# A change to a kernel

A Trainium2 kernel in Tile. Each change is traced through the code before it is run; then its result is given, and at the end why.

## The inputs

From the reference program:

~~~python
D_MODEL = 1024
BATCH = 1
SEQ = 512
DEPTH = 2
DEC_BATCH = 1
DEC_SEQ = 512
PAST_LEN = 128
RET_WIDTH = D_MODEL // 2
RET_HEADS = 4
RET_HEAD_DIM = RET_WIDTH // RET_HEADS
HY_WIDTH = D_MODEL // 4
POOL_WIDTH = D_MODEL // 4
POOL_GROUPS = 4
POOL_GROUP_DIM = POOL_WIDTH // POOL_GROUPS
POOL_WINDOWS = (2, 4, 8, 16)
IN_WIDTH = 4 * RET_WIDTH + 3 * HY_WIDTH + POOL_WIDTH
CHUNK = 128
ROPE_THETA = 10000.0
HY_ORDER = 2
HY_EMB_BANDS = 16
HY_EMB_DIM = 1 + 2 * HY_EMB_BANDS
HY_FILTER_HIDDEN = 64
HY_MIN_DECAY = math.log(1e-2) / 1.5
HY_MAX_DECAY = math.log(1e-2) / 0.3
D_FF = 2816
PLE_DIM = 256
EPS = 1e-6
kernel_name = "hybrid_retention_hyena_pool_encoder"
~~~

The reference program's inputs, by name, type and shape:

~~~text
x_prompt: float32 [1, 512, 1024]
x_sample: float32 [1, 512, 1024]
p_prompt: float32 [2, 1, 512, 256]
p_sample: float32 [2, 1, 512, 256]
norm_mix: float32 [2, 1024]
w_in: float32 [2, 1024, 3072]
ret_decay_fwd: float32 [2, 4]
ret_decay_bwd: float32 [2, 4]
ret_gn: float32 [2, 512]
hy_short_conv: float32 [2, 3, 768]
hy_w1: float32 [2, 33, 64]
hy_b1: float32 [2, 64]
hy_freq: float32 [2, 64]
hy_w2: float32 [2, 64, 64]
hy_b2: float32 [2, 64]
hy_w3: float32 [2, 64, 1024]
hy_bias: float32 [2, 2, 256]
pool_w: float32 [2, 4, 64, 64]
pool_scale: float32 [2, 256]
w_out: float32 [2, 1024, 1024]
norm_ffn: float32 [2, 1024]
ffn_w_up: float32 [2, 1024, 5632]
ffn_conv: float32 [2, 3, 2816]
ffn_w_down: float32 [2, 2816, 1024]
ple_w: float32 [2, 256, 1024]
ple_gate_w: float32 [2, 1024, 1024]
ple_norm: float32 [2, 1024]
norm_final: float32 [1024]
~~~

## The kernel

This version passes the check below. Parts that the changes do not touch are left out, as marked.

~~~python
from contextlib import ExitStack
import numpy as np
import concourse.bass as bass
import concourse.tile as tile
from concourse import mybir
from concourse._compat import with_exitstack
F32 = mybir.dt.float32
F16 = mybir.dt.float16
I32 = mybir.dt.int32
ACTF = mybir.ActivationFunctionType
ALU = mybir.AluOpType
PSUM = bass.MemoryType.PSUM
DRAM = bass.MemoryType.DRAM
T = 512
DM = 1024
NB = DM // 128
DEPTH = 2
# ... lines 18 to 24 stand in the diff
QS = 8.0
PS = 8.0
# ... lines 27 to 73 stand in the diff
        return (eng or self.nc.vector).tensor_tensor(out=out, in0=in0, in1=in1, op=op)
    def ts(self, out, in0, s1, s2=None, op0=ALU.mult, op1=None, eng=None):
# ... lines 76 to 86 stand in the diff
            self.tt(lo, src, hi, ALU.subtract)
        else:
            self.stt(lo, src, scale, hi, ALU.mult, ALU.subtract)
# ... lines 90 to 115 stand in the diff
        for i, kb in enumerate(order):
            first, last = i == 0, i == len(order) - 1
            x = xs[kb]
# ... lines 119 to 122 left out
        self.nc.tensor.matmul(out, lh, rh, start=first, stop=False)
        self.nc.tensor.matmul(out, lh, rl, start=False, stop=False)
        self.nc.tensor.matmul(out, ll, rh, start=False, stop=last)
    def rsqrt(self, src, n, scale):
        st = lambda dt, nm: self.sp.tile([128, 16], dt, tag="st", name=nm)[:, :n]
        nh, y, t, sh = st(F32, "nh"), st(I32, "y"), st(F32, "t"), st(I32, "sh")
        self.ts(t, src, scale, EPS, ALU.mult, ALU.add)
        self.ts(nh, t, -0.5)
        self.ts(sh, t.bitcast(I32), 1, None, ALU.logical_shift_right)
        self.ts(y, sh, -1.0, float(0x5F3759DF), ALU.mult, ALU.add)
        yf = y.bitcast(F32)
        for _ in range(3):
            self.tt(t, yf, yf, ALU.mult)
# ... lines 136 to 184 stand in the diff
            self.ts(f[:, 84:86], v[:, V_PSC:V_PSC + 2], MIXS)
            self.ts(f[:, 86:90], v[:, V_GN:V_GN + 4], MIXS / (PS * VS))
            self.vec.append(v)
            self.hcw.append(f[:, 0:18])
            self.fcw.append(f[:, 18:84])
# ... lines 190 to 196 stand in the diff
        st = lambda nm: self.sp.tile([128, 16], F32, tag="st", name=nm)[:, :n]
        ax, y, s, z, p = st("ax"), st("yy"), st("ss"), st("zz"), st("pp")
        self.ts(ax, x, -1.0)
        self.tt(ax, ax, x, ALU.min)
        self.act(y, ax, ACTF.Exp)
        self.ts(z, y, 2.0, None, ALU.add)
        self.nc.vector.reciprocal(out=z, in_=z)
        self.tt(s, y, z, ALU.mult)
        self.tt(z, s, s, ALU.mult)
        nc_ = [2.0 / (2 * k + 1) for k in range(9)]
        self.ts(p, z, nc_[8], nc_[7], ALU.mult, ALU.add)
        for k in range(6, -1, -1):
            self.tt(p, p, z, ALU.mult)
            self.ts(p, p, nc_[k], None, ALU.add)
# ... lines 211 to 232 stand in the diff
        c1 = 6.28125
        c2 = float(np.float32(2 * np.pi - c1))
# ... lines 235 to 243 left out
    def filter_thread(self, l, ev):
        nc, io = self.nc, self.io
# ... lines 246 to 250 left out
        for o in range(2):
            w = self.g(name="w3")
            self.load(w[0:64, :], io["w3"][l][:, o * T:(o + 1) * T])
            w3.append(w)
# ... lines 255 to 279 stand in the diff
                hf = self.g([128, 2, HYW], name="hfb")
                self.tt(hf, p.rearrange("p (d c) -> p d c", d=2), decb, ALU.mult)
                if j == 0:
                    nc.vector.memset(hf[0:1, 1, :], 0.0)
# ... lines 284 to 301 stand in the diff
            for dst, X, op in ((sa, S, ALU.add), (sb, S, ALU.subtract), (da, D, ALU.add), (db, D, ALU.subtract)):
                t = self.g(name="fold")
# ... lines 304 to 307 left out
        nc.vector.tensor_copy(sa1[0:1, :], sb[0][0:1, :])
        nc.vector.tensor_copy(sb[0][0:1, :], fl(S[0])[0:1, :])
        nc.vector.tensor_copy(da[0][0:1, :], fl(D[2])[0:1, :])
# ... lines 311 to 319 stand in the diff
            kt = self.g(name="khat")
            self.tt(kt, p, rec, ALU.mult)
            if kind != "i":
                self.tt(kt, kt, bias, ALU.add, nc.gpsimd)
            if kind == "r":
                self.kr[pr] = kt
            elif kind == "n":
# ... lines 327 to 333 stand in the diff
        self.act(c, p, ACTF.Copy, scale=w[:, n + j:n + j + 1])
        self.stt(c[:, 1:T], p[:, 0:T - 1], w[:, j:j + 1], c[:, 1:T])
        self.stt(c[:, 0:T - 1], p[:, 1:T], w[:, 2 * n + j:2 * n + j + 1], c[:, 0:T - 1])
        return c
    def fold(self, c):
        ab = self.g([128, 2, 256], name="ab")
# ... lines 340 to 346 left out
        for kb in range(2):
# ... lines 348 to 357 left out
    def spectrum(self, u, o, pr):
# ... lines 359 to 361 left out
        for cs in range(2):
            ab = (par + cs) % 2
# ... lines 364 to 367 left out
        kr = self.kr[pr][:, o * HYW:(o + 1) * HYW]
        kd = self.kd[pr][:, o * HYW:(o + 1) * HYW]
        bc = lambda a: a.rearrange("p (o c) -> p o c", o=1).to_broadcast([128, 2, HYW])
        t1 = self.g([128, 2, HYW], name="t1")
        t2 = self.g([128, 2, HYW], name="t2")
# ... lines 373 to 383 left out
    def inverse(self, y, cb):
# ... lines 385 to 396 left out
        self.act(qs, p[:, 1], scale=1.0 / 512)
        out = self.g(name="yv")
        self.stt(out[:, 0:256], p[:, 0], 1.0 / 512, qs, ALU.mult, ALU.add)
        self.stt(out[:, 511:255:-1], p[:, 0], 1.0 / 512, qs, ALU.mult, ALU.subtract)
        return out
    def load_dft(self):
        self.fwd, self.inv = [], []
        for i in range(4):
            f = self.g([128, 2, 2, 256], F16, name="fwd")
            self.load(f, self.io["dft_f"][i])
            self.fwd.append(f)
        for i in range(4):
            f = self.g([128, 2, 2, 256], F16, name="inv")
            self.load(f, self.io["dft_i"][i])
            self.inv.append(f)
    def pooling(self, p, b, rc):
        nc = self.nc
        gq = nc.gpsimd
# ... lines 415 to 445 left out
    def values(self, l, hf, h, s, tp, out):
# ... lines 447 to 449 left out
        for i in range(2):
            tok = slice((tp * 2 + i) * 128, (tp * 2 + i + 1) * 128)
# ... lines 452 to 455 left out
        mu = self.sp.tile([128, 16], F32, tag="st", name="mu")[:, 0:4]
# ... lines 457 to 463 left out
    def norm_steps(self, acc, scale, out):
        nc = self.nc
        cs = self.bank(name="cs")
# ... lines 467 to 482 stand in the diff
            self.stt(t, x[m], gain[:, m:m + 1], out[0], ALU.mult, ALU.mult)
            hm = self.g([128, 2, T], F16, name="h")
# ... lines 485 to 493 stand in the diff
        self.split(out[:, 0], out[:, 1], q, self.pscale[l][:, b:b + 1])
        mix[6 + b] = out
        yield 0.86, 2.0
        ev.set()
# ... lines 498 to 513 stand in the diff
                yield evs[4:6]
            ab = []
            for cb in range(2):
                z = self.inverse(y, cb)
                if o == 0:
                    self.tt(z, z, hy[2 + cb], ALU.mult)
                    ab.append(self.fold(z))
                else:
                    mx = self.g([128, 2, T], F16, name="mixh")
# ... lines 523 to 532 stand in the diff
            kk = slice(kb * 128, (kb + 1) * 128)
            k, q = qk["k"], qk["q"]
            self.pass3(p, k[:, 0, kk], k[:, 1, kk], q[:, 0], q[:, 1], True, True)
            t = self.g(name="st")
            self.stt(t, p, PS / (QS * QS * 128.0 ** 0.5), dec[:, (3 - kb) * 128:(3 - kb) * 128 + T], ALU.mult, ALU.mult)
# ... lines 538 to 544 stand in the diff
            j = (kb % 2) * 2 + hd % 2
            self.pass3(p, vt[:, 0, j], vt[:, 1, j], pt[kb][:, 0], pt[kb][:, 1], kb == 0, kb == 3)
        sq = self.g(name="sq")
# ... lines 548 to 583 stand in the diff
                if name[0] == "v":
                    if name[2] == "0":
                        v.append([])
                        for tp in range(2):
                            self.values(l, int(name[1]), h, s, tp, v[-1])
                            yield 5.2, 0.0
# ... lines 590 to 599 stand in the diff
                elif name[:2] == "pl":
                    b = int(name[2])
                    if b == 0:
                        pw = self.g(name="poolw")
                        self.load(pw[:, 0:256], io["poolw"][l])
# ... lines 605 to 610 left out
                elif name[0] == "q":
                    qk = {"q": self.rotate(p)}
# ... lines 613 to 616 left out
                else:
# ... lines 618 to 621 left out
                    dec = self.dp.tile([128, 896], F32, tag="dec", name="dec")
                    nc.sync.dma_start(out=dec, in_=self.ddec[l, hd])
                    yield 5.15, 0.0
                    done.append(Event())
                    self.spawn(self.head_thread(l, hd, qk, v, sg, dec, mix, done[-1]))
            h = None
            yield done
            src = io["x"] if l == 0 else self.xsp
            x = []
            acc = None
            for m in range(NB):
                t = self.g(name="x")
                self.load(t, src[s, m])
                p = self._proj(l, f"o{m}", mix, s)
# ... lines 636 to 681 stand in the diff
                w = self.weight(l, f"p{m // 4}", s)[:, :, (m % 4) * 256:(m % 4 + 1) * 256]
                p = self.bank(name="pe")
# ... lines 684 to 686 left out
                acc = self.sumsq(acc, t)
                e.append(t)
                yield 1.3, 0.0
            ev = Event()
            self.spawn(self.ple_thread(e, acc, vec, ev))
            acc = None
            for m in range(NB):
# ... lines 694 to 697 left out
                if m == 0:
                    yield [ev]
                self.tt(sg, sg, e[m], ALU.mult, nc.gpsimd)
# ... lines 701 to 717 stand in the diff
            self.stt(e[m], e[m], vec[:, V_PLE + m:V_PLE + m + 1], out[0], ALU.mult, ALU.mult)
        yield 0.0, 1.0
        ev.set()
    def spawn(self, gen):
        t = Thread(gen, len(self.threads))
        t.ready = self.clock
        self.threads.append(t)
        return t
    def schedule(self, mains):
        for t in mains:
            t.main = True
        while True:
            live = [t for t in self.threads if not t.over]
# ... lines 731 to 733 left out
            for t in live:
                if t.wait is not None:
                    if any(e.time is None for e in t.wait):
                        continue
                    t.ready = max([t.ready] + [e.time for e in t.wait])
                    t.wait = None
                if t is mains[0] and not mains[1].over and self.pos[0] - self.pos[1] >= LAG:
                    continue
                able.append(t)
            now = [t for t in able if t.ready <= self.clock + 0.05]
# ... lines 744 to 750 stand in the diff
    def _proj(self, l, nm, h, s, n=8):
        p = self.bank(name=nm)
# ... lines 753 to 771 stand in the diff
        self.owner = None
    def set(self, time=None):
        self.time = Thread.now if time is None else time
class Thread:
# ... lines 776 to 781 stand in the diff
            r = next(self.gen)
        except StopIteration:
            self.over = True
            return
        if isinstance(r, list):
            self.wait = list(r)
        else:
            k.clock += r[0]
            self.ready = k.clock + r[1]
# ... lines 791 to 797 stand in the diff
    lo = (a - hi.astype(np.float64)).astype(np.float16)
    return hi, lo
def tables():
# ... lines 801 to 803 left out
    half = 64
    inv = f4(10000.0) ** (-np.arange(half, dtype=f4) / f4(half))
# ... lines 806 to 827 left out
    dec = np.exp(-(tl * deltas[None, :]).astype(np.float64)).astype(f4)[order]
# ... lines 829 to 834 left out
        for cs in range(2):
# ... lines 836 to 849 left out
    mats = []
    for kind, pr in (("r", 0), ("r", 1), ("n", 0), ("r", 2), ("r", 3), ("i", 0), ("i", 1), ("i", 2), ("i", 3)):
# ... lines 852 to 861 left out
def pack(inp, depth=DEPTH):
# ... lines 863 to 874 left out
    for l in range(depth):
# ... lines 876 to 888 left out
            put(l, f"g{h}", wi[:, 1536 + h * 128:1664 + h * 128])
        for m in range(NB):
# ... lines 891 to 897 stand in the diff
            put(l, f"fu{j}", a["ffn_w_up"][l][:, DFF + j * 128:DFF + (j + 1) * 128])
    out["w"] = w.reshape(depth * NT, 128, 1024)
    col = lambda v: v.reshape(-1, 128).T
    vec = np.zeros((depth, 128, V_END), f4)
# ... lines 902 to 925 left out
def kernel(**inputs):
# ... lines 927 to 929 left out
    arrays, io = {}, {}
    for name, v in pack(inputs).items():
        arrays[f"in_{name}"] = v
        io[name] = nc.dram_tensor(f"in_{name}", v.shape, mybir.dt.from_np(v.dtype), kind="ExternalInput").ap()
# ... lines 934 to 939 left out
~~~

## The check

Each version is built for the chip and then run in the instruction-level simulator with its race detector on. The run must end, and the outputs must be finite and agree with the reference within bounds. A version can fail by a data race, a semaphore race, a deadlock, NaN or inf, wrong values, a read of memory that it has not written, or a refusal by the build. The simulator fills memory that was never written with NaN and refuses most reads of bytes that still belong to an earlier tile. Tile gives a tile its slot at its first write; tiles of one tag take their slots in the order in which the code first writes them, while other ready work may be reordered; a deadlock over slots is found when the kernel is built. The race detector takes semaphore waits and drains, with what follows from them, as order. Queue order serves between TensorE's matmuls and transposes, except in the row-tile case below; on another engine it does not order a compute instruction's write after an earlier compute instruction's read, whatever the distance. It also counts as data races, when nothing orders them, two engines on one PSUM bank and 32-partition quadrant, reads included; two matmuls from different row tiles of one tiling mode into one bank and quadrant; and two Pool instructions in which different Q7 cores both read or both write the same 16 partitions, the cores being counted from each operand's start partition. A wait on an engine's compute instruction covers its earlier compute instructions. Most reads of SBUF or PSUM bytes last written under another tensor's name are refused, padding included.

## Change 1, to the kernel above

~~~diff
--- before.py
+++ after.py
@@ -18,7 +18,7 @@
 HEADS = 4
 DFF = 2816
 NPAIR = DFF // 128
-THIRDS = [(0, 8), (8, 15), (15, 22)]
+PARTS = [(0, 6), (6, 12), (12, 17), (17, 22)]
 HYW = 256
 EPS = 1e-6
 WS = 64.0
@@ -27,47 +27,84 @@
 VS = 4.0
 MIXS = 16.0
 FFS = 8.0
-LAG = 3
-AHEAD = 2
+RS = 64.0
+LAG = 5
+LAT = {
+    "cs": (0.9, 8.0),
+    "h": (0.0, 8.0),
+    "pool": (0.0, 11.0),
+    "fold": (0.0, 6.0),
+    "tok": (0.9, 4.0),
+    "spec": (0, 10.0),
+    "inv": (0, 8.0),
+    "qk": (0.0, 5.0),
+    "pt": (2.6, 8.0),
+    "ov": (2.6, 3.0),
+    "mixr": (0.0, 3.5),
+    "x": (0, 3.0),
+    "act": (0, 2.5),
+    "xs": (0.0, 1.0),
+    "e": (0.0, 3.0),
+    "xf": (0.0, 4.0),
+}
+AHEAD = 21.0
+WBUFS = 9
 V_NMIX, V_NFFN, V_PLE, V_GN, V_HYC, V_FC, V_PSC, V_LGF, V_LGB, V_END = 0, 8, 16, 24, 28, 46, 112, 114, 118, 122
 def tile_order():
-    names = ["hy0", "hy1", "hy2", "hy3", "pl0", "pl1", "hy4", "hy5", "v00", "v01", "v10", "v11"]
-    for h in range(HEADS):
-        names += [f"q{h}", f"k{h}", f"g{h}"]
-    names += [f"o{m}" for m in range(NB)]
-    for t, (a, b) in enumerate(THIRDS):
-        for j in range(a, b):
-            names += [f"fg{j}", f"fu{j}"]
-        names += [f"d{t}_{m}" for m in range(NB)]
-    names += ["p0", "p1"]
-    names += [f"s{m}" for m in range(NB)]
-    return names
-TILES = tile_order()
+    names = ["v00", "v01", "v10", "v11"]
+    for h, more in enumerate((["hy0", "hy1", "hy2", "hy3"], ["hy4", "hy5", "pl0"], ["pl1"], [])):
+        names += [f"q{h}", f"k{h}", f"g{h}"] + more
+    names += [f"o{m}" for m in range(NB)] + ["fg0", "fu0"]
+    tiles, steps = list(names), list(names)
+    for j in range(1, NPAIR):
+        tiles += [f"fg{j}", f"fu{j}"]
+        seven = [f"f{j}.{q}" for q in range(7)]
+        if j == 1:
+            steps += seven
+        else:
+            last = steps.pop(cut)
+            steps[cut:cut] = [seven[0], last, seven[1], seven[2]]
+            steps += seven[3:]
+        cut = len(steps) - 1
+        for t, (a, b) in enumerate(PARTS):
+            if j == b - 1:
+                ds = [f"d{t}_{m}" for m in range(NB)]
+                tiles += ds
+                steps += ds
+    more = ["p0", "p1"] + [f"s{m}" for m in range(NB)]
+    return tiles + more, steps + more
+def step_time(name):
+    if "." in name:
+        return 2.58
+    if name[0] == "d":
+        a, b = PARTS[int(name[1])]
+        return 1.29 * (b - a)
+    return 10.3
+TILES, STEPS = tile_order()
 TILE_AT = {n: i for i, n in enumerate(TILES)}
-NT = len(TILES)
+STEP_AT = {n: i for i, n in enumerate(STEPS)}
+NT, NS = len(TILES), len(STEPS)
 class Trunk:
     def __init__(self, ctx, tc, io, dbg=None, depth=DEPTH):
         self.tc, self.nc, self.io, self.dbg, self.depth = tc, tc.nc, io, dbg or {}, depth
         pool = lambda name, bufs, **k: ctx.enter_context(tc.tile_pool(name=name, bufs=bufs, **k))
         self.cp = pool("const", 1)
-        self.wr = pool("wraw", 3)
-        self.wp = pool("wsplit", LAG + AHEAD + 2)
-        self.gp = pool("gen", 70)
+        self.wr = pool("wraw", 4)
+        self.wp = pool("wsplit", WBUFS)
+        self.gp = pool("gen", 64)
         self.pp = pool("pad", 4)
         self.dp = pool("decay", 2)
         self.sp = pool("stat", 12)
         self.ps = pool("psum", 8, space=PSUM)
         self.dr = pool("dram", 1, space=DRAM)
         self.wt = {}
-        self.wnext = 0
-        self.last_act = None
+        self.plan_weights()
     def g(self, shape=(128, T), dt=F32, name="g"):
         return self.gp.tile(list(shape), dt, tag="g", name=name)
     def bank(self, shape=(128, T), dt=F32, name="ps"):
         return self.ps.tile(list(shape), dt, tag="ps", name=name)
     def act(self, out, in_, func=ACTF.Copy, **k):
-        self.last_act = self.nc.scalar.activation(out=out, in_=in_, func=func, **k)
-        return self.last_act
+        return self.nc.scalar.activation(out=out, in_=in_, func=func, **k)
     def stt(self, out, in0, scalar, in1, op0=ALU.mult, op1=ALU.add):
         return self.nc.vector.scalar_tensor_tensor(out=out, in0=in0, scalar=scalar, in1=in1, op0=op0, op1=op1)
     def tt(self, out, in0, in1, op, eng=None):
@@ -76,11 +113,9 @@
         k = {} if op1 is None else {"op1": op1}
         return (eng or self.nc.vector).tensor_scalar(out=out, in0=in0, scalar1=s1, scalar2=s2, op0=op0, **k)
     def load(self, out, in_):
-        if self.last_act is None:
-            self.nc.sync.dma_start(out=out, in_=in_)
-        else:
-            with self.tc.issue_after(self.last_act.ins if hasattr(self.last_act, "ins") else self.last_act):
-                self.nc.scalar.dma_start(out=out, in_=in_)
+        self.nc.sync.dma_start(out=out, in_=in_)
+    def store(self, out, in_):
+        self.nc.scalar.dma_start(out=out, in_=in_)
     def split(self, hi, lo, src, scale=1.0):
         self.act(hi, src, scale=scale)
         if isinstance(scale, float) and scale == 1.0:
@@ -90,26 +125,88 @@
     def dump(self, name, ap):
         if name in self.dbg:
             self.nc.sync.dma_start(out=self.dbg[name], in_=ap)
-    def prep(self, upto):
-        total = self.depth * NT
-        while self.wnext < min(upto + 1, total):
-            i = self.wnext
-            name = TILES[i % NT]
-            n = 1024
-            if name[0] == "d":
-                a, b = THIRDS[int(name[1])]
-                n = (b - a) * 128
-            raw = self.wr.tile([128, 1024], F32, tag="wraw", name="wraw")
-            spl = self.wp.tile([128, 2, 1024], F16, tag="wspl", name="wspl")
-            self.nc.sync.dma_start(out=raw[:, :n], in_=self.io["w"][i][:, :n])
-            self.split(spl[:, 0, :n], spl[:, 1, :n], raw[:, :n], WS)
-            self.wt[i] = spl
-            self.wnext += 1
-    def weight(self, layer, name, s):
-        i = layer * NT + TILE_AT[name]
-        self.pos[s] = i
-        self.prep(i + AHEAD)
-        return self.wt[i]
+    def plan_weights(self):
+        self.pieces, self.need, self.at = [], [], []
+        clock, wants = 0.0, []
+        for i in range(self.depth * NS):
+            l, name = divmod(i, NS)
+            name = STEPS[name]
+            j, _, q = name.partition(".")
+            if not q:
+                self.pieces.append((self.piece_tile, l, name))
+                wants.append(self.pieces[-1])
+            else:
+                if q == "0":
+                    at = len(self.pieces) - (5 if self.pieces[-1][0] == self.piece_pair else 0)
+                    self.pieces.insert(at, (self.piece_load, l, j))
+                    self.pieces += [(self.piece_pair, l, j, k) for k in range(7)]
+                wants.append((self.piece_pair, l, j, (0, 2, 3, 4, 5, 6, 6)[int(q)]))
+            self.at.append(clock)
+            clock += step_time(name)
+        where = {p[1:]: k for k, p in enumerate(self.pieces)}
+        for w in wants:
+            self.need.append(max(self.need[-1:] + [where[w[1:]] + 1]))
+        self.wnext = 0
+        self.live = []
+    def room(self):
+        here = min(self.pos)
+        self.live = [u for u in self.live if u >= here]
+        return len(self.live) < WBUFS
+    def prep(self, i):
+        while self.wnext < self.need[i]:
+            assert self.room()
+            self.piece()
+        k = i
+        while k + 1 < len(self.at) and self.at[k + 1] <= self.at[i] + AHEAD:
+            k += 1
+        while self.wnext < self.need[k] and self.room():
+            self.piece()
+    def piece(self):
+        p = self.pieces[self.wnext]
+        p[0](*p[1:])
+        self.wnext += 1
+    def wtile(self, l, last):
+        self.live.append(l * NS + STEP_AT[last])
+        return self.wp.tile([128, 2, 1024], F16, tag="wspl", name="wspl")
+    def raw(self, l, name):
+        n = 1024
+        if name[0] == "d":
+            a, b = PARTS[int(name[1])]
+            n = (b - a) * 128
+        raw = self.wr.tile([128, 1024], F32, tag="wraw", name="wraw")
+        self.load(raw[:, :n], self.io["w"][l * NT + TILE_AT[name]][:, :n])
+        return raw, n
+    def piece_tile(self, l, name):
+        raw, n = self.raw(l, name)
+        spl = self.wtile(l, name)
+        self.split(spl[:, 0, :n], spl[:, 1, :n], raw[:, :n], WS)
+        self.wt[l, name] = spl
+    def piece_load(self, l, j):
+        self.wt[l, j] = [self.raw(l, "fg" + j[1:])[0], self.raw(l, "fu" + j[1:])[0]]
+    def piece_pair(self, l, j, k):
+        g, u = self.wt[l, j]
+        a11, a12, a21, a22 = g[:, 0:512], g[:, 512:1024], u[:, 0:512], u[:, 512:1024]
+        if k in (0, 1, 3, 5):
+            self.wt[l, j, k] = self.wtile(l, f"{j}.{(1, 6, 3, 5)[(0, 1, 3, 5).index(k)]}")
+        t, half, q, src = ((0, 0, 0, a11), (1, 0, 6, a22), (0, 1, 1, a22), (3, 0, 2, a12), (3, 1, 3, a11),
+                           (5, 0, 4, a12), (5, 1, 5, a21))[k]
+        gq = self.nc.gpsimd
+        if k == 2:
+            self.tt(a22, a21, a22, ALU.add, gq)
+            self.tt(a21, a11, a21, ALU.subtract, gq)
+        elif k == 4:
+            self.tt(a11, a22, a11, ALU.subtract, gq)
+        elif k == 5:
+            self.tt(a12, a12, a11, ALU.subtract, gq)
+        w = self.wt[l, j, t][:, :, half * 512:half * 512 + 512]
+        self.split(w[:, 0], w[:, 1], src, WS)
+        self.wt[l, f"{j}.{q}"] = w
+    def weight(self, l, name, *ss):
+        i = l * NS + STEP_AT[name]
+        for s in ss:
+            self.pos[s] = i
+        self.prep(i)
+        return self.wt[l, name]
     def mm3(self, out, w, xs, n=8, order=None):
         order = list(order or range(n))
         wv = w[:, :, 0:n * 128].rearrange("p l (k f) -> p l k f", k=n)
@@ -136,49 +233,31 @@
             self.tt(t, t, nh, ALU.mult)
             self.stt(yf, t, 1.5, yf, ALU.add, ALU.mult)
         return yf
-    def rstd_bank(self, acc, scale):
-        nc = self.nc
-        cs = self.bank(name="cs")
-        for b in range(4):
-            nc.tensor.matmul(cs[:, b:b + 1], acc[:, b * 128:(b + 1) * 128], self.ones[:, 0:1], start=True, stop=True)
-        r = self.rsqrt(cs[:, 0:4], 4, scale)
-        dg = self.g(name="dg")
-        for b in range(4):
-            self.ts(dg[:, b * 128:(b + 1) * 128], self.ident, r[:, b:b + 1])
-        out = self.bank(name="rb")
-        nc.tensor.matmul(out, self.ones, dg, start=True, stop=True)
-        return out
-    def sumsq(self, acc, x, scale=1.0):
+    def sumsq(self, acc, x, scale=1.0, eng=None):
         sq = self.g(name="sq")
         self.act(sq, x, ACTF.Square, scale=scale)
         if acc is None:
             return sq
         new = self.g(name="acc")
-        self.tt(new, acc, sq, ALU.add, self.nc.gpsimd)
+        self.tt(new, acc, sq, ALU.add, eng)
         return new
-    def norm_h(self, x, acc, gain):
-        rb = self.rstd_bank(acc, 1.0 / DM)
-        h = []
-        for m in range(NB):
-            t = self.g(name="hn")
-            self.stt(t, x[m], gain[:, m:m + 1], rb, ALU.mult, ALU.mult)
-            hm = self.g([128, 2, T], F16, name="h")
-            self.split(hm[:, 0], hm[:, 1], t)
-            h.append(hm)
-        return h
-    def consts(self):
+    def load_first(self):
         nc, cp, io = self.nc, self.cp, self.io
         self.ident = cp.tile([128, 128], F32, name="ident")
         self.ident16 = cp.tile([128, 128], F16, name="ident16")
         self.ones = cp.tile([128, 128], F32, name="ones")
         nc.vector.memset(self.ones, 1.0)
-        nc.sync.dma_start(out=self.ident, in_=io["ident"])
+        self.ones16 = cp.tile([128, 128], F16, name="ones16")
+        nc.vector.memset(self.ones16, 1.0 / RS)
+        self.load(self.ident, io["ident"])
         nc.vector.tensor_copy(self.ident16, self.ident)
         self.rope = cp.tile([128, 2, T], F32, name="rope")
+    def consts(self):
+        nc, cp, io = self.nc, self.cp, self.io
         self.vec, self.fcw, self.hcw, self.pscale, self.gns = [], [], [], [], []
         for l in range(self.depth):
             v = cp.tile([128, V_END], F32, name=f"vec{l}")
-            nc.sync.dma_start(out=v, in_=io["vec"][l])
+            self.load(v, io["vec"][l])
             f = cp.tile([128, 108], F32, name=f"scaled{l}")
             self.ts(f[:, 0:18], v[:, V_HYC:V_HYC + 18], 1.0 / WS)
             self.ts(f[:, 18:84], v[:, V_FC:V_FC + 66], 1.0 / WS)
@@ -190,7 +269,7 @@
             self.pscale.append(f[:, 84:86])
             self.gns.append(f[:, 86:90])
         self.nfin = cp.tile([128, NB], F32, name="nfin")
-        nc.sync.dma_start(out=self.nfin, in_=io["nfin"])
+        self.load(self.nfin, io["nfin"])
         self.ddec = self.dr.tile([self.depth, HEADS, 128, 896], F32, name="ddec")
         self.xsp = self.dr.tile([2, NB, 128, T], F32, name="xsp")
     def log_sigmoid(self, out, x, n):
@@ -211,22 +290,23 @@
         self.tt(p, p, s, ALU.mult)
         self.ts(ax, x, 0.0, None, ALU.min)
         self.tt(out, ax, p, ALU.subtract)
-    def decay_tables(self):
+    def decay_thread(self, l, ev):
         nc, io = self.nc, self.io
         dpm = [[self.g(name="dpm")[:, 0:448] for _ in range(2)] for _ in range(2)]
         for c in range(2):
             for k in range(2):
-                nc.sync.dma_start(out=dpm[c][k], in_=io["dpm"][:, k, c * 448:(c + 1) * 448])
-        for l in range(self.depth):
-            lg = self.cp.tile([128, 8], F32, name=f"lg{l}")
-            self.log_sigmoid(lg, self.vec[l][:, V_LGF:V_LGF + 8], 8)
-            for h in range(HEADS):
-                for c in range(2):
-                    d = self.g(name="dect")[:, 0:448]
-                    self.ts(d, dpm[c][1], lg[:, 4 + h:5 + h])
-                    self.stt(d, dpm[c][0], lg[:, h:h + 1], d)
-                    self.act(d, d, ACTF.Exp)
-                    nc.sync.dma_start(out=self.ddec[l, h][:, c * 448:(c + 1) * 448], in_=d)
+                self.load(dpm[c][k], io["dpm"][:, k, c * 448:(c + 1) * 448])
+        lg = self.cp.tile([128, 8], F32, name=f"lg{l}")
+        self.log_sigmoid(lg, self.vec[l][:, V_LGF:V_LGF + 8], 8)
+        yield 0.0, 4.0
+        for h in range(HEADS):
+            for c in range(2):
+                d = self.g(name="dect")[:, 0:448]
+                self.ts(d, dpm[c][1], lg[:, 4 + h:5 + h])
+                self.stt(d, dpm[c][0], lg[:, h:h + 1], d)
+                self.act(d, d, ACTF.Exp)
+                self.store(out=self.ddec[l, h][:, c * 448:(c + 1) * 448], in_=d)
+            yield 0.0, 8.0
     def sine(self, a):
         k = self.g(name="sk")[0:64, :]
         big = 12582912.0
@@ -255,25 +335,29 @@
         bias = self.g(name="bias")
         self.load(bias, io["hbias"][l])
         w1, w2, b1, fr, b2 = fw[0:33, 0:64], fw[0:64, 64:128], fw[0:64, 128:129], fw[0:64, 129:130], fw[0:64, 130:131]
+        yield 0.0, 0.0
         a = self.g(name="fa")
         p = self.bank(name="fp")
         nc.tensor.matmul(p[0:64, :], w1, ft[0:33, :], start=True, stop=True)
         self.ts(a[0:64, :], p[0:64, :], b1, fr, ALU.add, ALU.mult)
         self.sine(a[0:64, :])
-        yield 0.9, 5.0
+        yield 0.9, 8.0
         a2 = self.g(name="fa2")
         p = self.bank(name="fp")
         nc.tensor.matmul(p[0:64, :], w2, a[0:64, :], start=True, stop=True)
         self.ts(a2[0:64, :], p[0:64, :], b2, fr, ALU.add, ALU.mult)
         self.sine(a2[0:64, :])
-        yield 0.9, 5.0
+        yield 0.9, 8.0
         S = [self.g([128, 2, HYW], name=f"fs{j}") for j in range(4)]
         D = [self.g([128, 2, HYW], name=f"fd{j}") for j in range(4)]
         tot = self.g([128, 2, HYW], name="ftot")
+        decs = []
+        for j in range(2):
+            dec = self.g(name="fdec")
+            self.load(dec, io["fdecay"][:, 2 * j:2 * j + 2])
+            decs.append(dec)
         for j in range(4):
-            dec = self.g(name="fdec")
-            self.load(dec[:, 0:HYW], io["fdecay"][:, j])
-            decb = dec[:, 0:HYW].rearrange("p (o c) -> p o c", o=1).to_broadcast([128, 2, HYW])
+            decb = decs[j // 2][:, (j % 2) * HYW:(j % 2 + 1) * HYW].rearrange("p (o c) -> p o c", o=1).to_broadcast([128, 2, HYW])
             for o in range(2):
                 p = self.bank(name="fp")
                 nc.tensor.matmul(p, a2[0:64, j * 128:(j + 1) * 128], w3[o][0:64, :], start=True, stop=True)
@@ -284,18 +368,18 @@
                 ab = self.g([128, 2, HYW], name="fabs")
                 self.act(ab, hf, ACTF.Abs)
                 if j == 0:
-                    self.tt(tot[:, o], ab[:, 0], ab[:, 1], ALU.add, nc.gpsimd)
+                    self.tt(tot[:, o], ab[:, 0], ab[:, 1], ALU.add)
                 else:
-                    self.tt(tot[:, o], tot[:, o], ab[:, 0], ALU.add, nc.gpsimd)
-                    self.tt(tot[:, o], tot[:, o], ab[:, 1], ALU.add, nc.gpsimd)
+                    self.tt(tot[:, o], tot[:, o], ab[:, 0], ALU.add)
+                    self.tt(tot[:, o], tot[:, o], ab[:, 1], ALU.add)
                 self.tt(S[j][:, o], hf[:, 0], hf[:, 1], ALU.add)
                 self.tt(D[j][:, o], hf[:, 0], hf[:, 1], ALU.subtract)
-                yield 0.9, (0.0 if (j, o) != (3, 1) else 6.0)
+                yield 0.9, (3.0 if (j, o) != (3, 1) else 9.0)
         p = self.bank(name="fp")
         nc.tensor.matmul(p, self.ones, tot.rearrange("p o c -> p (o c)"), start=True, stop=True)
         rec = self.g(name="frec")
         nc.vector.reciprocal(out=rec, in_=p)
-        yield 0.9, 6.0
+        yield 0.9, 12.0
         fl = lambda t: t.rearrange("p o c -> p (o c)")
         sa, sb, da, db = [], [], [], []
         for k in range(2):
@@ -311,9 +395,13 @@
         use = [("r", 0, sa), ("r", 1, [sa1, sa[1]]), ("n", 0, sa), ("r", 2, sb), ("r", 3, sb),
                ("i", 0, db), ("i", 1, db), ("i", 2, da), ("i", 3, da)]
         self.kr, self.kd, self.kn = [None] * 4, [None] * 4, None
+        mats = []
         for i, (kind, pr, src) in enumerate(use):
-            m = self.g([128, 2, 128], name="fmat")
-            self.load(m, io["fdft"][i])
+            while len(mats) < min(i + 3, len(use)):
+                m = self.g([128, 2, 128], name="fmat")
+                self.load(m, io["fdft"][len(mats)])
+                mats.append(m)
+            m = mats[i]
             p = self.bank(name="fp")
             for k in range(2):
                 nc.tensor.matmul(p, m[:, k, :], src[k], start=k == 0, stop=k == 1)
@@ -327,7 +415,7 @@
                 self.kn = kt
             else:
                 self.kd[pr] = kt
-            yield 1.75, 0.0
+            yield 1.75, 2.0
         ev.set()
     def conv3(self, p, w, j, n):
         c = self.g(name="conv")
@@ -467,16 +555,23 @@
         for b in range(4):
             nc.tensor.matmul(cs[:, b:b + 1], acc[:, b * 128:(b + 1) * 128], self.ones[:, 0:1], start=True, stop=True)
         r = self.rsqrt(cs[:, 0:4], 4, scale)
-        dg = self.g(name="dg")
+        rh = self.sp.tile([128, 16], F16, tag="st", name="rh")[:, 0:4]
+        rl = self.sp.tile([128, 16], F32, tag="st", name="rl")[:, 0:4]
+        self.ts(rh, r, RS)
+        self.stt(rl, r, RS, rh, ALU.mult, ALU.subtract)
+        dg = self.g([128, 2, T], F16, name="dg")
         for b in range(4):
-            self.ts(dg[:, b * 128:(b + 1) * 128], self.ident, r[:, b:b + 1])
-        yield 0.2, 3.0
+            self.ts(dg[:, 0, b * 128:(b + 1) * 128], self.ident16, r[:, b:b + 1], RS, ALU.mult, ALU.mult)
+            self.ts(dg[:, 1, b * 128:(b + 1) * 128], self.ident16, rl[:, b:b + 1])
+        yield LAT["cs"]
         rb = self.bank(name="rb")
-        nc.tensor.matmul(rb, self.ones, dg, start=True, stop=True)
+        nc.tensor.matmul(rb, self.ones16, dg[:, 0], start=True, stop=False)
+        nc.tensor.matmul(rb, self.ones16, dg[:, 1], start=False, stop=True)
         out.append(rb)
-        yield 0.86, 0.0
-    def h_steps(self, x, acc, gain, h):
+        yield 0.44, 0.0
+    def h_steps(self, s, x, acc, gain, h, keep=None):
         out = []
+        self.threads[s].urgent = True
         yield from self.norm_steps(acc, 1.0 / DM, out)
         for m in range(NB):
             t = self.g(name="hn")
@@ -485,9 +580,12 @@
             self.act(hm[:, 0], t)
             self.tt(hm[:, 1], t, hm[:, 0], ALU.subtract, self.nc.gpsimd if m % 2 else None)
             h.append(hm)
-        yield 0.0, 7.0
+            if keep is not None:
+                keep.append(t)
+        yield LAT["h"]
+        self.threads[s].urgent = False
     def pool_thread(self, l, b, m, u, pw, mix, ev):
-        yield 0.0, 11.0
+        yield LAT["pool"]
         q = self.bank(name="pq")
         self.nc.tensor.matmul(q, pw, m, start=True, stop=True)
         out = self.g([128, 2, T], F16, name="mixp")
@@ -498,16 +596,16 @@
     def hyena_thread(self, hy, evs, mix, ev):
         yield evs[0:2]
         ab = [self.fold(hy[cb]) for cb in range(2)]
-        yield 0.0, 4.0
+        yield LAT["fold"]
         for o in range(2):
             u = self.to_tokens(ab)
-            yield 0.9, 3.0
+            yield LAT["tok"]
             if o == 0:
                 yield [self.khat_ev]
             y = []
             for pr in range(4):
                 y.append(self.spectrum(u, o, pr))
-                yield 1.3, (0.0 if pr < 3 else 7.0)
+                yield 1.3, (0.0 if pr < 3 else LAT["spec"][1])
             if o == 0:
                 yield evs[2:4]
             else:
@@ -523,10 +621,10 @@
                     self.stt(z, z, MIXS, hy[4 + cb], ALU.mult, ALU.mult)
                     self.split(mx[:, 0], mx[:, 1], z)
                     mix[4 + cb] = mx
-                yield 2.6, (0.0 if cb == 0 else 5.0)
+                yield 2.6, (0.0 if cb == 0 else LAT["inv"][1])
         ev.set()
     def head_thread(self, l, hd, qk, v, sg, dec, mix, ev):
-        yield 0.0, 3.0
+        yield LAT["qk"]
         pt = []
         for kb in range(4):
             p = self.bank(name="sc")
@@ -538,7 +636,7 @@
             s = self.g([128, 2, T], F16, name="pt")
             self.split(s[:, 0], s[:, 1], t)
             pt.append(s)
-        yield 2.6, 4.0
+        yield LAT["pt"]
         p = self.bank(name="ov")
         for kb in range(4):
             vt = v[hd // 2][kb // 2]
@@ -548,36 +646,37 @@
         self.act(sq, p, ACTF.Square, scale=1.0 / (PS * VS))
         t = self.g(name="rr")
         self.stt(t, p, self.gns[l][:, hd:hd + 1], sg, ALU.mult, ALU.mult)
-        yield 2.6, 1.5
+        yield LAT["ov"]
         out = []
         yield from self.norm_steps(sq, 1.0 / 128, out)
         self.tt(t, t, out[0], ALU.mult)
         mx = self.g([128, 2, T], F16, name="mixr")
         self.split(mx[:, 0], mx[:, 1], t)
         mix[hd] = mx
-        yield 0.0, 2.5
+        yield LAT["mixr"]
         ev.set()
     def main_thread(self, s):
         nc, io = self.nc, self.io
+        me = self.threads[s]
         x = []
         acc = None
         for m in range(NB):
             t = self.g(name="x")
             nc.sync.dma_start(out=t, in_=io["x"][s, m])
             x.append(t)
+        yield 0.0, 0.0
+        self.threads[s].urgent = True
         for m in range(NB):
             acc = self.sumsq(acc, x[m])
-        yield 0.0, 10.0
+        yield 0.0, (9.0 if s == 0 else 4.0)
         for l in range(self.depth):
             vec = self.vec[l]
             h = []
-            yield from self.h_steps(x, acc, vec[:, V_NMIX:V_NMIX + NB], h)
+            yield from self.h_steps(s, x, acc, vec[:, V_NMIX:V_NMIX + NB], h)
             x = None
             hw = self.hcw[l]
             mix = [None] * NB
             done = []
-            if s == 0:
-                self.load_dft()
             hy, hev = [], [Event() for _ in range(6)]
             v = []
             for name in TILES[:TILE_AT["o0"]]:
@@ -590,10 +689,12 @@
                     continue
                 p = self._proj(l, name, h, s)
                 if name[:2] == "hy":
+                    if name == "hy0" and s == 0:
+                        self.load_dft()
                     j = int(name[2])
                     hy.append(self.conv3(p, hw, j, 6))
                     yield 5.15, 0.0
-                    hev[j].set(self.clock + 2.5)
+                    hev[j].set(self.clock + 3.0)
                     if j == 0:
                         done.append(Event())
                         self.spawn(self.hyena_thread(hy, hev, mix, done[-1]))
@@ -636,46 +737,46 @@
                 self.stt(t, p, 1.0 / (WS * MIXS), t)
                 acc = self.sumsq(acc, t)
                 x.append(t)
-                yield 5.15, (0.0 if m < 7 else 3.0)
+                me.urgent = m == 7
+                yield 5.15, (0.0 if m < 7 else LAT["x"][1])
             mix = None
             h = []
-            yield from self.h_steps(x, acc, vec[:, V_NFFN:V_NFFN + NB], h)
-            fcw = self.fcw[l]
-            for ti, (a, b) in enumerate(THIRDS):
-                acts = []
-                for j in range(a, b):
-                    c = self.conv3(self._proj(l, f"fg{j}", h, s), fcw, j, NPAIR)
-                    self.act(c, c, ACTF.Gelu_apprx_tanh)
-                    yield 5.15, 0.0
-                    p = self._proj(l, f"fu{j}", h, s)
-                    self.stt(c, p, FFS / WS, c, ALU.mult, ALU.mult)
-                    at = self.g([128, 2, T], F16, name="at")
-                    self.split(at[:, 0], at[:, 1], c)
-                    acts.append(at)
-                    yield 5.15, (0.0 if j < b - 1 else 2.5)
-                if ti == 2:
-                    h = None
-                for m in range(NB):
-                    p = self._proj(l, f"d{ti}_{m}", acts, s, n=b - a)
-                    self.stt(x[m], p, 1.0 / (WS * FFS), x[m])
-                    yield 0.645 * (b - a), 0.0
-                if ti == 1 and s == 1 and l + 1 < self.depth:
-                    self.khat_ev = Event()
-                    self.spawn(self.filter_thread(l + 1, self.khat_ev))
+            f = self.ffn[l]
+            yield from self.h_steps(s, x, acc, vec[:, V_NFFN:V_NFFN + NB], h, f.hn[s])
+            f.h[s], f.x[s] = h, x
+            if s == 1:
+                self.ffn_sums(f)
+            c = self.conv3(self._proj(l, "fg0", h, s), self.fcw[l], 0, NPAIR)
+            self.act(c, c, ACTF.Gelu_apprx_tanh)
+            yield 5.15, 0.0
+            self.gated(f, s, c, self._proj(l, "fu0", h, s))
+            yield 5.15, 0.0
+            h = None
+            if s == 0:
+                yield [f.done]
+            else:
+                yield from self.ffn_joint(l, f)
+                f.done.set(self.clock)
+                yield 0.0, 0.0
+            acts, t = f.acts[s], len(PARTS) - 1
+            f.acts[s] = None
+            pe = []
+            for k in range(2):
+                pin = self.g(name="pin")
+                self.load(pin, io["p"][l, s, k])
+                q = self.g([128, 2, T], F16, name="psp")
+                self.split(q[:, 0], q[:, 1], pin)
+                pe.append(q)
+            for m in range(NB):
+                self.down(l, t, m, s, acts, x)
+                yield 0.645 * len(acts), 0.0
             acts = None
             xs = []
             for m in range(NB):
                 t = self.g([128, 2, T], F16, name="xs")
                 self.split(t[:, 0], t[:, 1], x[m])
                 xs.append(t)
-            pe = []
-            for k in range(2):
-                t = self.g(name="pin")
-                self.load(t, io["p"][l, s, k])
-                q = self.g([128, 2, T], F16, name="psp")
-                self.split(q[:, 0], q[:, 1], t)
-                pe.append(q)
-            yield 0.0, 3.0
+            yield LAT["xs"]
             e = []
             acc = None
             for m in range(NB):
@@ -701,17 +802,113 @@
                 self.tt(x[m], x[m], sg, ALU.add)
                 acc = self.sumsq(acc, x[m])
                 if l + 1 < self.depth:
-                    nc.sync.dma_start(out=self.xsp[s, m], in_=x[m])
+                    self.store(out=self.xsp[s, m], in_=x[m])
             e = xs = None
-            yield 0.0, 4.0
+            me.urgent = True
+            yield LAT["xf"]
         out = []
         yield from self.norm_steps(acc, 1.0 / DM, out)
         for m in range(NB):
             t = self.g(name="out")
             self.stt(t, x[m], self.nfin[:, m:m + 1], out[0], ALU.mult, ALU.mult)
             nc.sync.dma_start(out=io["y"][s, m], in_=t)
+    def gated(self, f, s, c, up):
+        self.stt(c, up, FFS / WS, c, ALU.mult, ALU.mult)
+        at = self.g([128, 2, T], F16, name="at")
+        self.split(at[:, 0], at[:, 1], c)
+        f.acts[s].append(at)
+    def ffn_sums(self, f):
+        (a, b), gq = f.hn, self.nc.gpsimd
+        f.sums = [[], [], [], []]
+        def part(i, t):
+            o = self.g([128, 2, T], F16, name="hs")
+            self.split(o[:, 0], o[:, 1], t)
+            f.sums[i].append(o)
+        for k in range(4):
+            self.tt(a[k], b[k], a[k], ALU.subtract, gq if k % 2 else None)
+            part(0, a[k])
+        for k in range(4):
+            self.tt(b[k], b[k + 4], b[k], ALU.subtract, gq)
+            self.tt(b[k + 4], b[k + 4], a[k], ALU.subtract)
+            part(1, b[k + 4])
+        for k in range(4):
+            part(2, b[k])
+        for k in range(4):
+            self.tt(a[k + 4], a[k + 4], b[k + 4], ALU.subtract, gq)
+            part(3, a[k + 4])
+        f.hn = None
+    def down(self, l, t, m, s, acts, x):
+        p = self._proj(l, f"d{t}_{m}", acts, s, n=len(acts))
+        self.stt(x[m], p, 1.0 / (WS * FFS), x[m])
+    def ffn_joint(self, l, f):
+        nc, fcw = self.nc, self.fcw[l]
+        b11, b21, b22 = f.h[0][0:4], f.h[0][4:8], f.h[1][4:8]
+        t1, t2, t3, t4 = f.sums
+        f.h = f.sums = None
+        right = (b11, t1, b21, t2, b22, t3, t4)
+        state = {}
+        first = STEP_AT["f1.0"]
+        end = STEP_AT[f"d{len(PARTS) - 1}_0"]
+        for name in STEPS[first:end]:
+            if name[0] == "d":
+                t, m = int(name[1]), int(name[3:])
+                for s in range(2):
+                    if m == 0:
+                        f.down[s], f.acts[s] = f.acts[s], f.acts[s][PARTS[t][1] - PARTS[t][0]:]
+                    self.weight(l, name, 0, 1)
+                    self.down(l, t, m, s, f.down[s][:PARTS[t][1] - PARTS[t][0]], f.x[s])
+                    if m == NB - 1:
+                        f.down[s] = None
+                yield 1.29 * (PARTS[t][1] - PARTS[t][0]), 0.0
+                if (t, m) == (1, NB - 1) and l + 1 < self.depth:
+                    self.khat_ev = Event()
+                    self.spawn(self.filter_thread(l + 1, self.khat_ev))
+                continue
+            j, q = name[1:].split(".")
+            j, q = int(j), int(q)
+            w = self.weight(l, name, 0, 1)
+            st = state.setdefault(j, {})
+            if q in (0, 1, 2):
+                st["XYZ"[q]] = self.bank(name="f" + "xyz"[q])
+            p = st["XYZXYXX"[q]]
+            self.product(p, w, right[q], q < 3)
+            if q == 0:
+                st["r1"] = self.g(name="r1")
+                self.act(st["r1"], p)
+            elif q == 1:
+                st["r5"] = self.g(name="r5")
+                self.act(st["r5"], p)
+            elif q == 2:
+                self.tt(st["r1"], p, st["r1"], ALU.add)
+                st["c0"] = self.conv3(st.pop("r1"), fcw, j, NPAIR)
+                self.act(st["c0"], st["c0"], ACTF.Gelu_apprx_tanh)
+                del st["Z"]
+            elif q == 3:
+                st["r2"] = self.g(name="r2")
+                self.act(st["r2"], p)
+            elif q == 4:
+                self.tt(st["r2"], p, st["r2"], ALU.add)
+                st["c1"] = self.conv3(st.pop("r2"), fcw, j, NPAIR)
+                self.act(st["c1"], st["c1"], ACTF.Gelu_apprx_tanh)
+                del st["Y"]
+            elif q == 5:
+                self.tt(st["r5"], p, st["r5"], ALU.add)
+                self.gated(f, 1, st.pop("c1"), st.pop("r5"))
+            else:
+                self.gated(f, 0, st.pop("c0"), p)
+                del state[j]
+            st = p = None
+            yield 2.58, 0.0
+    def product(self, out, w, xs, first):
+        for kb in range(4):
+            wh, wl = (w[:, i, kb * 128:(kb + 1) * 128] for i in range(2))
+            mm = lambda a, b, start=False, stop=False: self.nc.tensor.matmul(
+                out, a, b, start=start, stop=stop, skip_group_check=not first)
+            mm(wh, xs[kb][:, 0], start=first and kb == 0)
+            mm(wh, xs[kb][:, 1])
+            mm(wl, xs[kb][:, 0], stop=kb == 3)
     def ple_thread(self, e, acc, vec, ev):
-        yield 0.0, 3.0
+        yield LAT["e"]
         out = []
         yield from self.norm_steps(acc, 1.0 / DM, out)
         for m in range(NB):
@@ -744,7 +941,7 @@
             if not now:
                 first = min(t.ready for t in able)
                 now = [t for t in able if t.ready <= first + 0.05]
-            now.sort(key=lambda t: (t.main, t.at))
+            now.sort(key=lambda t: (t.main and not t.urgent, t.at))
             t = now[0]
             self.clock = max(self.clock, t.ready)
             t.step(self)
@@ -753,19 +950,33 @@
         self.mm3(p, self.weight(l, nm, s), h, n=n)
         return p
     def run(self):
-        self.consts()
         self.threads = []
         self.clock = 0.0
         self.pos = [0, 0]
+        self.khat_ev = Event()
+        self.ffn = [Ffn() for _ in range(self.depth)]
         a = self.spawn(self.main_thread(0))
         b = self.spawn(self.main_thread(1))
+        self.load_first()
         a.step(self)
+        a.step(self)
+        self.consts()
+        f = self.spawn(self.filter_thread(0, self.khat_ev))
+        f.step(self)
+        f.ready = 18.0
+        self.prep(0)
+        b.step(self)
+        b.ready = 24.0
+        b.urgent = True
+        self.load(self.rope, self.io["rope"])
         self.clock = 0.0
-        self.khat_ev = Event()
-        self.spawn(self.filter_thread(0, self.khat_ev))
-        self.nc.sync.dma_start(out=self.rope, in_=self.io["rope"])
-        self.decay_tables()
+        for l in range(self.depth):
+            self.spawn(self.decay_thread(l, None)).ready = 45.0 + 400.0 * l
         self.schedule([a, b])
+class Ffn:
+    def __init__(self):
+        self.h, self.x, self.hn, self.sums = [None, None], [None, None], [[], []], None
+        self.acts, self.down, self.done = [[], []], [None, None], Event()
 class Event:
     def __init__(self):
         self.time = None
@@ -776,6 +987,7 @@
     now = 0.0
     def __init__(self, gen, at):
         self.gen, self.at, self.ready, self.wait, self.over, self.main = gen, at, 0.0, None, False, False
+        self.urgent = False
     def step(self, k):
         Thread.now = max(self.ready, k.clock)
         try:
@@ -791,7 +1003,7 @@
 @with_exitstack
 def trunk_kernel(ctx: ExitStack, tc: tile.TileContext, io, dbg=None, depth=DEPTH):
     k = Trunk(ctx, tc, io, dbg, depth)
-    with tc.manual_schedule(engines={mybir.EngineType.PE}):
+    with tc.manual_schedule(engines={mybir.EngineType.PE, mybir.EngineType.SP}):
         k.run()
 def _parts(a):
     hi = a.astype(np.float16)
@@ -891,7 +1103,7 @@
             c = slice(m * 128, (m + 1) * 128)
             put(l, f"o{m}", a["w_out"][l][:, c])
             put(l, f"s{m}", a["ple_gate_w"][l][:, c])
-            for t, (k0, k1) in enumerate(THIRDS):
+            for t, (k0, k1) in enumerate(PARTS):
                 put(l, f"d{t}_{m}", a["ffn_w_down"][l][k0 * 128:k1 * 128, c])
         for j in range(NPAIR):
             put(l, f"fg{j}", a["ffn_w_up"][l][:, j * 128:(j + 1) * 128])
~~~

### Trace

1. Hunks in order.
- `THIRDS` becomes `PARTS` (6, 6, 5, 5). `STEPS` is new, with seven products per pair from pair 1 on.
- Pools: `wraw` 3 to 4, `wsplit` 7 to 9, `gen` 70 to 64.
- Loads go on SP, the `ddec` and `xsp` stores on ScalarE's queue.
- `prep` is replaced by planned pieces. GpSimd combines raw weights in place.
- `norm_steps`: rstd becomes fp16 high and low parts, against `ones16` = 1/64.
- Decay tables become a thread, the filter thread yields more, `fdft` loads run ahead.
- FFN: joint seven-product form, banks X, Y, Z, `ffn_sums`, `f.acts`, `f.down`.
- Start order, the `urgent` flag, and SP in manual order.

2. Is the seven-product algebra right? Left sides: q0 A11, q1 A21+A22, q2 A12, q3 S2 = S1-A11, q4 A12-S2, q5 A11-A21, q6 A22. Right sides: B11, T1 = B12-B11, B21, T2 = B22-T1, B22, T3 = B22-B12, T4 = B21-T2. `"XYZXYXX"` puts q0, q3, q5, q6 in X and q1, q4 in Y. Gate of sequence 0 is q0+q2. Gate of sequence 1 is q0+q3+q1+q4. Up of sequence 1 is X after q5 plus r5. Up of sequence 0 is X after q6. These are Winograd's four sums, signs included.

3. Does accumulation survive reads between products? Only q0, q1, q2 start with `start=True`, each in its own bank. The Trainium skill says (PSUM) that a synchronised read inside a group is allowed and that a later matmul without `first_mm` adds where the bit is set. Nothing else takes X or Y before its last read, and each is a full 2 KiB bank.

4. Are the weight slices overwritten too early? k=1 splits the original a22 before k=2 adds into it. k=3 splits a12 before k=5 changes it, and k=4 reads S1 from a22. Tile 0 holds q0 and q1, tile 1 holds q6, tile 3 holds q2 and q3, tile 5 holds q4 and q5. The `last` names 1, 6, 3, 5 match. All operands are SBUF fp32, legal on GpSimd.

5. Can `wraw` or `assert self.room()` fail in the joint part? Two raw tiles belong to pair j and two to pair j+1, four in all. At d0_0, pair 6 holds tiles 1, 3 and 5 for q6, q3 and q4/q5, plus the first three d tiles: 6 of 9.

6. Is `ddec` read before it is written? Main 0 is ready at 9, cs gives 17.9, h gives about 26.3. Counting main 0 alone, four value steps of 5.2 reach 47.1, q0 52.3, k0 57.4, then g0 reads. The layer 0 decay thread is ready at 45 and is sorted ahead of the non-urgent main. Its first step runs soon after 45, so head 0 is stored before k0. Heads 1 to 3 follow every 8 while main runs other tiles. Layer 1 starts at 445, well before layer 1's g0.

7. Is the rstd scaling right? `rh` holds 64r rounded to fp16, `rl` the remainder. `dg` high is ident times r times 64 in fp16, low is the remainder on the diagonal. `ones16` of 1/64 restores r.

8. Does `gen` hold all live tiles with 64 slots? A tile `[128, 2, T]` in F16 and `(128, T)` in F32 are one 2 KiB slot each. In `ffn_joint` every pair reads `b11`, `b21`, `b22` (4 tiles each, 12) and `t1`..`t4` (16). `f.x` holds 8 per sequence, 16. These 44 stay live until pair 21 or beyond. At the end of part 0 the acts add 12, making 56, plus a few of r1, r5, c0. That fits in 64.

9. Part 1 ends alike. Then, with l = 0, `if (t, m) == (1, NB - 1)` spawns the filter thread for layer 1. Its results go to `self.g(name="khat")`: four `kr`, four `kd` and one `kn`, nine slots, all read only by layer 1's hyena threads. Fixed live tiles become 44 + 9 = 53 once it has finished. The filter's yields come to roughly 100 time units, while parts 2 and 3 take ten pairs of about 18, so it finishes inside the joint part.

10. Last pair, j = 21, layer 0. Acts of pairs 17 to 20 are live for both sequences: 8, making 61. At q = 4, `c0` waits for q6, `r5` waits for q5, and `st["r2"]` is the input of `self.conv3(st.pop("r2"), ...)`, whose tile `c = self.g(name="conv")` takes another slot at its first write. The total is 61 + 4 = 65 against 64.

11. Could one of the 65 leave before the conv write? `r2` is read by that very write and two later `stt`. `c0` and `r5` are read after q6 and q5. The acts are read by d3 products, later in PE's order. The h and sum tiles are still needed by q5 and q6: `t3` and `t4` certainly (8), while `b11`, `t1`, `b21`, `t2`, `b22` have had their last read by q4 of pair 21. So pair 21 may pass: step 10 overcounts. Take pair 20, q4: acts of 17 to 19 are 6, giving 53 + 6 + 4 = 63. That fits too.

12. The earlier window needs the same care. In part 2 the filter is in progress. When it reaches j = 3, o = 1 it holds S and D (8), `tot`, `a2`, two `w3`, `bias`, the second `fdec`, `hf` and `ab`: 16. Minimum delay from spawn is about 19 plus seven steps of 3.9, near 46, in which main runs about 14 product steps: pairs 12 and 13 complete, acts 4. Pair 14 adds `r5` and `c0` or so. The total is 44 + 16 + 4 + 2 = 66, more when each yield waits out a 2.58 step. Every one of the 44 is needed by pairs 14 to 21 or by the d2 and d3 steps.

13. Does a later filter stage relieve it? In the `khat` loop with kt 5, `da` and `db` 4, `fmat` up to 3, `bias` and `rec` 2, it holds 14, with acts near 8 to 10: 66 to 68. At d2_0, acts 10, khat 9 if finished, and pair 17's `r5` and `c0` give 44 + 21 = 65. Three windows exceed 64.

14. Is excess only a delay? First writes of tag g keep code order. The waiting write blocks later `r1`, `at` and `hf`. In step 12's window the held acts leave only after d2 products, which stand later in PE's manual order and need acts not yet written. The 44 leave only after pair 21. So in step 12's window likely nothing frees a slot.

15. Weighing: algebra, PSUM, weight slots and decay order close. The `gen` count during the layer 1 filter thread exceeds 64 in program order, independent of engine timing. The exact interleaving rests on estimated clocks and some left-out lines, so a margin remains. The forecast is a slot deadlock found at build.

Verdict before the run: it deadlocks (chance of passing: 30 in 100).

### Result

The version deadlocked.

~~~text
DeadlockException: Deadlock detected!
Tile conv_8000 (needed by I-8001, InstActivation from kernel.py::107) is waiting for a slot of tag 'g' of pool 'gen' (bufs=64); all of that tag's slots are held by at_7507, at_7549, at_7682, at_7734, at_7852, at_7904, bias_7456, conv_7952, fd0_7646, fd1_7647, fd2_7648, fd3_7649, fdec_7653, fs0_7642, fs1_7643, fs2_7644, fs3_7645, ftot_7650, h_4699, h_4704, h_4709, h_4714, h_4719, h_4724, h_4729, h_4734, h_4958, h_4963, h_4968, h_4973, hs_4977, hs_4981, hs_4985, hs_4989, hs_4994, hs_4999, hs_5004, hs_5009, hs_5012, hs_5015, hs_5018, hs_5021, hs_5025, hs_5029, hs_5033, hs_5037, r2_7983, r5_7933,  [cut]
If the tiles on a line above must be live at the same time, raise bufs= for their tag or give some of them another tag.
  line 1147, in kernel: with tile.TileContext(nc) as tc:
~~~

## Trying a fix

Step 12 found it. The printed holders, cut after `r5_7933`, are 48: 28 `h`/`hs`, 6 `at`, 11 filter tiles, 3 temporaries; likely the 16 of `f.x` complete 64. `conv_8000` is the sixty-fifth. The layer 1 filter must start once the joint inputs are gone.

~~~diff
--- before.py
+++ after.py
@@ -805,4 +805,7 @@
                     self.store(out=self.xsp[s, m], in_=x[m])
             e = xs = None
+            if s == 0 and l + 1 < self.depth:
+                self.khat_ev = Event()
+                self.spawn(self.filter_thread(l + 1, self.khat_ev))
             me.urgent = True
             yield LAT["xf"]
@@ -861,7 +864,4 @@
                         f.down[s] = None
                 yield 1.29 * (PARTS[t][1] - PARTS[t][0]), 0.0
-                if (t, m) == (1, NB - 1) and l + 1 < self.depth:
-                    self.khat_ev = Event()
-                    self.spawn(self.filter_thread(l + 1, self.khat_ev))
                 continue
             j, q = name[1:].split(".")
~~~

Without the filter the joint part holds about 44 inputs, at most 12 acts and a few temporaries, near 60. The filter now starts beside layer 1's normalisation, much as in layer 0, and its event exists before sequence 0's hyena needs it. The risk is a new peak while sequence 1 still holds `x`, `xs` and `e`: 24, plus about 10 for sequence 0 and 16 for the filter, fits in 64. Later attention overlap is less certain. Chance of passing: 77 in 100.

The patched version passed the check.

The run confirms that starting the filter after the joint part ends the deadlock, and no second fault showed; the patched version was not run on a chip. The patch cures the fault for the check. It gives up the overlap of the layer 1 filter with the joint FFN, keeping the seven products and the 64 slots. The two hunks, one move, were not tested apart. The "must" of the try is too strict: the message itself names a higher `bufs` or another tag as ways out, and neither was tried. That `f.x` fills the cut part stays likely.

## Why change 1 failed

The rule that decides the case is the stated one: a tile gets its slot at its first write, and tiles of one tag are first written in code order, so a full tag cannot drain when every holder still has a use that cannot run until the waiting write has run.

Before the change, the filter also started in the middle of the FFN, but beside 32 fixed tiles (`h` and `x` of two sequences) with 70 slots.

On a chip. The build stops while the instructions are being ordered, so no program exists and nothing reaches a chip.

The trace in hindsight. The forecast of the trace was right. Steps 12 and 14 decided it. Step 12 has the window but not its composition. "pairs 12 and 13 complete, acts 4": six acts are held, so likely pairs 12 to 14 are complete and pair 15 is at q4. "about 14 product steps": from f12.3 to f15.4 there are 4 + 7 + 7 + 5 = 23. Its filter count of 16 was 11 at the stop, likely: the printed names stand in alphabetical order, and `fa2`, `fabs` and `hfb` are not among them; the last matmul that reads `fa2` is also the last that reads `w3`. Step 10's "65 against 64" was withdrawn by step 11. Step 14's "The 44 leave only after pair 21" is too wide: by step 11, 20 of them have their last read by q4 of pair 21, which changes nothing at the stop. The windows of step 13 were not reached: the build stopped earlier, and in the patched version the filter no longer runs there.

To carry over. When a change raises the tiles that live through a long phase or lowers `bufs`, add to them the tiles of every thread spawned inside that phase, at its peak, and compare with the slots of that tag. If the sum is larger, ask whether some holder can leave without the waiting write: if one can, the write is only delayed; if none can, it is a deadlock.
